# A change to a kernel

A Trainium2 kernel in Tile for eight cores. Each change is traced through the code before it is run; then its result is given, and at the end why.

## The inputs

From the reference program:

~~~python
D_MODEL = 1024
BATCH = 1
SEQ = 256
DEPTH = 1
N_MEM = 256
DA_HEADS = 4
DA_HEAD_DIM = 64
DA_V_DIM = 2 * DA_HEAD_DIM
DA_WIDTH = DA_HEADS * 2 * DA_HEAD_DIM
ROPE_THETA = 10000.0
Q_BLOCK = 128
SSM_WIDTH = 512
SSM_GROUP = 16
SSM_GROUPS = SSM_WIDTH // SSM_GROUP
SSM_STATE = 64
X_HEADS = 4
X_HEAD_DIM = D_MODEL // X_HEADS
N_EXPERTS = 32
TOP_K = 4
D_FF = D_MODEL
SWIGLU_LIMIT = 7.0
SWIGLU_ALPHA = 1.702
MOE_BLOCK = 256
EPS = 1e-6
IN_WIDTH = 3 * DA_WIDTH + SSM_WIDTH + 2 * D_MODEL
IN_SPLITS = (DA_WIDTH, 2 * DA_WIDTH, 3 * DA_WIDTH, 3 * DA_WIDTH + SSM_WIDTH, 3 * DA_WIDTH + SSM_WIDTH + D_MODEL)
kernel_name = 'hybrid_diffattn_s5_moe_encoder_layer'
~~~

The reference program's inputs, by name, type and shape, before any split over the cores:

~~~text
x: bfloat16 [1, 256, 1024]
mem: bfloat16 [1, 256, 1024]
norm_mix_g: bfloat16 [1, 1024]
w_in: bfloat16 [1, 1024, 4096]
lambda_q1: bfloat16 [1, 64]
lambda_k1: bfloat16 [1, 64]
lambda_q2: bfloat16 [1, 64]
lambda_k2: bfloat16 [1, 64]
subln_g: bfloat16 [1, 128]
ssm_a_re: bfloat16 [1, 2, 32, 64]
ssm_a_im: bfloat16 [1, 2, 32, 64]
ssm_log_dt: bfloat16 [1, 2, 32]
ssm_b_re: bfloat16 [1, 2, 32, 64, 16]
ssm_b_im: bfloat16 [1, 2, 32, 64, 16]
ssm_c_re: bfloat16 [1, 2, 32, 16, 64]
ssm_c_im: bfloat16 [1, 2, 32, 16, 64]
ssm_d: bfloat16 [1, 512]
w_glu: bfloat16 [1, 512, 1024]
w_branch_attn: bfloat16 [1, 512, 1024]
w_branch_ssm: bfloat16 [1, 512, 1024]
w_mix_out: bfloat16 [1, 1024, 1024]
norm_cross_g: bfloat16 [1, 1024]
norm_mem_g: bfloat16 [1, 1024]
w_xq: bfloat16 [1, 1024, 1024]
w_xkv: bfloat16 [1, 1024, 2048]
w_xo: bfloat16 [1, 1024, 1024]
norm_ffn_g: bfloat16 [1, 1024]
w_router: bfloat16 [1, 1024, 32]
b_router: bfloat16 [1, 32]
w_e1: bfloat16 [1, 32, 1024, 2048]
b_e1: bfloat16 [1, 32, 2048]
w_e2: bfloat16 [1, 32, 1024, 1024]
b_e2: bfloat16 [1, 32, 1024]
norm_final_g: bfloat16 [1024]
~~~

## The kernel

This version passes the check below. Parts that the changes do not touch are left out, as marked.

~~~python
import math
import numpy as np
from concourse import mybir
import concourse.bass as bass
ACT = mybir.ActivationFunctionType
ALU = mybir.AluOpType
AX = mybir.AxisListType
BF = mybir.dt.bfloat16
F16 = mybir.dt.float16
F32 = mybir.dt.float32
I32 = mybir.dt.int32
ALL8 = ("core_a", "core_b", "hbm")
CAP = 64
RING = 28
OUTSTANDING = 4
NB = ((0, 768), (768, 1024))
def input_shard_spec():
    return {
        "ssm_a_re": (None, None, ALL8, None),
        "ssm_a_im": (None, None, ALL8, None),
        "ssm_log_dt": (None, None, ALL8),
        "ssm_b_re": (None, None, ALL8, None, None),
# ... lines 23 to 39 left out
def kernel(tc, ins, outs):
    nc = tc.nc
    V, S, G, T, D = nc.vector, nc.scalar, nc.gpsimd, nc.tensor, nc.sync
    groups = [list(range(8))]
# ... lines 44 to 49 left out
    with contextlib.ExitStack() as st:
        K = st.enter_context(tc.sbuf_pool(name="K", bufs=1))
# ... lines 52 to 55 left out
        SM = st.enter_context(tc.sbuf_pool(name="SM", bufs=1))
        RG = st.enter_context(tc.sbuf_pool(name="RG", bufs=RING))
        PS = st.enter_context(tc.psum_pool(name="PS", bufs=8))
        def t2(shape, dt, name):
            return P2.tile(shape, dt, name=name, tag="k2")
        def t1(shape, dt, name):
            return P1.tile(shape, dt, name=name, tag="k1")
        def t5(shape, dt, name):
            return P5.tile(shape, dt, name=name, tag="k5")
        def t4(shape, dt, name):
            return P4.tile(shape, dt, name=name, tag="k4")
        def ring(shape, dt, name):
            return RG.tile(shape, dt, name=name, tag="ring")
        def ps(shape, dt, name):
            return PS.tile(shape, dt, name=name, tag="ps")
        def keep(shape, dt, name):
            return K.tile(shape, dt, name=name)
        def small(name, n=4):
            return SM.tile([128, n], F32, name=name)
        ET = mybir.EngineType
# ... lines 76 to 83 left out
        head_s = pid_s // 2
        mhalf = keep([128, 8], F32, "mhalf")
        V.memset(mhalf[:], -0.5)
        vecs = SM.tile([32, 128], BF, name="vecs")
        vecs2 = SM.tile([32, 128], BF, name="vecs2")
        V.memset(vecs[:], 0.0)
        V.memset(vecs2[:], 0.0)
        ones32 = keep([128, 128], F32, "ones32")
        V.memset(ones32[:], 1.0)
        cpi2 = small("cpi2", 1)
        V.memset(cpi2[:], math.pi / 2)
        BX = t2([128, 2, 4, 4, 16], F16, "BX")
        V.memset(BX[:], 0.0)
        CL = t2([128, 3, 4, 4, 16], F16, "CL")
        V.memset(CL[:], 0.0)
        warm = small("warm", 1)
        S.activation(warm[:], mhalf[:, 0:1], ACT.Exp)
        ldt = SM.tile([4, 2], BF, name="ldt")
        id32 = keep([128, 128], F32, "id32")
        G.dma_start(ldt[:], ins["ssm_log_dt"][0].rearrange("d (g s) -> (d g) s", s=2))
        G.dma_start(vecs[4:8, :], ins["ssm_a_re"][0].rearrange("d (g s) p -> (d g) (s p)", s=2))
        G.dma_start(vecs[8:12, :], ins["ssm_a_im"][0].rearrange("d (g s) p -> (d g) (s p)", s=2))
        G.dma_start(vecs[16:24, :], ins["norm_mix_g"][0].rearrange("(k p) -> k p", p=128))
        G.affine_select(id32[:], ones32[:], pattern=[[1, 128]], compare_op=ALU.is_equal, fill=0.0, base=0, channel_multiplier=-1)
        iot = keep([128, 256], F32, "iot")
        G.iota(iot[:], pattern=[[1, 256]], base=0, channel_multiplier=0, allow_small_or_imprecise_dtypes=True)
        G.dma_start(vecs2[3:4, 0:64], ins["ssm_d"][:, :])
        G.dma_start(vecs2[2:3, :], ins["subln_g"][:, :])
# ... lines 112 to 114 left out
        head = pid // 2
        half = pid % 2
        spread = t5([32, 2, 128], F16, "spread")
        quarter = id32[0:32, 0:32].unsqueeze(1)
        V.tensor_copy(spread[:, 0, :].rearrange("p (a r) -> p a r", a=4), quarter.to_broadcast([32, 4, 32]))
        for a_, sign in ((0, -1.0), (1, 1.0)):
            V.tensor_scalar(spread[:, 1, :].rearrange("p (a r) -> p a r", a=4)[:, a_::2, :], quarter.to_broadcast([32, 2, 32]), sign, None, ALU.mult)
        w_in = ins["w_in"]
        def cols(dst, src, c0, n):
            D.dma_start(dst, src[0, :, bass.ds(c0, n)].rearrange("(k p) c -> p k c", p=128))
        wA = ring([128, 2048], BF, "wA")
        wu = wA[:, 0:512].rearrange("p (k c) -> p k c", k=8)
# ... lines 127 to 133 left out
        bre = SM.tile([128, 4, 16], BF, name="bre")
        bim = SM.tile([128, 4, 16], BF, name="bim")
# ... lines 136 to 139 left out
        cre = SM.tile([64, 2, 64], BF, name="cre")
        cim = SM.tile([64, 2, 64], BF, name="cim")
# ... lines 142 to 148 left out
        cols(wgs, w_in, pid_s * 128 + 3072, 128)
        wD = t2([128, 8, 128], BF, "wD")
        wglu, wbs = wD[0:64], wD[64:128]
        for i in range(2):
            D.dma_start(wglu[:, :, 64 * i:64 * i + 64],
                        ins["w_glu"][0, :, bass.ds(pid_s * 64 + 512 * (1 - i), 64)].rearrange("(r p) c -> p r c", p=64))
        wxk = ring([128, 8, 256], BF, "wxk")
        cols(wxk[:], ins["w_xkv"], head_s * 256, 256)
# ... lines 157 to 161 left out
        D.dma_start(wmix[:], ins["w_mix_out"][0].rearrange("(r p i) c -> p r (i c)", p=64, i=2))
        wxo = t2([128, 8, 128], BF, "wxo")[:]
        wxq = ring([128, 8, 256], BF, "wxq")
        D.dma_start(wxq[:], ins["w_xq"][0].rearrange("(k p) c -> p k c", p=128))
        D.dma_start(wxo.rearrange("p (h i) c -> p h (i c)", i=2), ins["w_xo"][0].rearrange("(h p i) c -> p h (i c)", h=4, i=2))
        ech = []
        chunk = {}
        def stream(dst, src):
            d_ = D.dma_start(dst, src)
            ahead = 8 if len(ech) >= 92 else OUTSTANDING
            if len(ech) >= ahead:
                tc.add_manual_dep(d_.ins, ech[-ahead].ins.name,
                                  mybir.DependencyInfo(mybir.DependencyClass.Sync, mybir.DependencyReason.DATA), reason="pace")
            ech.append(d_)
        gown = keep([128, 128], BF, "gown")
        grow = SM.tile([1, 128], BF, name="grow")
        for e in range(4):
            for k in range(8):
                if (e, k) == (1, 0):
                    for (c0, c1), o_ in zip(NB, (0, 768)):
                        w_ = (c1 - c0) // 8
                        D.dma_start(grow[:, c0 // 8:c1 // 8], ins["norm_final_g"][bass.ds(pid_s * w_ + o_, w_)].unsqueeze(0))
                t = ring([128, 2, 1024], BF, "ech")
                for u in range(2):
                    stream(t[:, u, :], ins["w_e1"][0, e, 128 * k:128 * k + 128, 1024 * u:1024 * u + 1024])
                chunk[e, 1, k] = t
        for blk in range(4):
            for pr in range(2):
                pair = (2 * pr, 2 * pr + 1)
                for e in pair:
                    chunk[e, 2, blk] = ring([128, 8, 256], BF, "ech")
                for u in range(2):
                    for e in pair:
                        for f0, f1 in ((4, 6), (6, 8)) if (e, u, blk) == (3, 1, 3) else ((4 * u, 4 * u + 4),):
                            stream(chunk[e, 2, blk][:, f0:f1, :],
                                   ins["w_e2"][0, e, 128 * f0:128 * f1, 256 * blk:256 * blk + 256].rearrange("(f p) d -> p f d", p=128))
        OA = keep([128, 8, 128], F16, "OA")
        YX = keep([128, 8, 256], F16, "YX")
        YG, OS, XO = YX[0:64], YX[64:128], YX
        MH = keep([128, 2064], F32, "MH")
        MG = [MH[0:64, 0:1024].bitcast(F16).rearrange("p (r t) -> p r t", r=8), YX[0:64]]
        HC = MH[:, 1024:1536].bitcast(F16).rearrange("p (r t) -> p r t", r=8)
        HS = MH[:, 2048:2064].rearrange("p (r t) -> p r t", r=8)
        T6f = MH[:, 0:1296].rearrange("p (r t) -> p r t", r=8)
        T6 = T6f.bitcast(F16)
        idb = keep([128, 128], BF, "idb")
        V.tensor_copy(idb[:], id32[:])
        id16 = keep([128, 128], F16, "id16")
        V.tensor_copy(id16[:], id32[:])
        perm = keep([128, 128], F16, "perm")
        V.tensor_copy(perm[:].rearrange("p (c t r) -> p c t r", c=2, t=2),
                      id32[:].rearrange("p (c t r) -> p c t r", c=2, t=2)[:, :, ::-1, :])
        def rms_a(ss, n, width, name):
            a = small(name + "_a", n)
            V.tensor_scalar(a[:], ss, 1.0 / width, 1e-6, ALU.mult, ALU.add)
            r = small(name + "_r", n)
            return a, r
        def rms(ss, n, width, name):
            a, r = rms_a(ss, n, width, name)
            G.tensor_tensor(r[:], a[:], mhalf[:, 0:n], ALU.pow)
            return r
        vp = ps([128, 32], BF, "vp")
        vT = SM.tile([128, 32], F32, name="vT")
        xss = small("xss", 2)
        jk0 = t2([128, 1024], BF, "jk0")
        jk1 = t2([128, 1024], BF, "jk1")
        V.tensor_tensor_reduce(jk1[:], x[:, 0, :], x[:, 0, :], 1.0, 0.0, ALU.mult, ALU.add, xss[:, 0:1])
        V.tensor_copy(vecs[0:4, :].rearrange("r (s p) -> r s p", s=2), ldt[:].unsqueeze(2).to_broadcast([4, 2, 64]))
        T.transpose(vp[:], vecs[:], idb[0:32, 0:32])
        S.activation(jk0[:], x[:, 1, :], ACT.Square, accum_out=xss[:, 1:2])
        V.tensor_copy(vT[:], vp[:])
        dt4 = small("dt4")
        S.activation(dt4[:], vT[:, 0:4], ACT.Exp)
        xr = rms(xss[:], 2, 1024.0, "hn")
        xown = t5([128, 2, 128], BF, "xown")
        G.tensor_copy(xown[:], x[:, :, bass.ds(pid * 128, 128)])
        G.dma_start(vecs2[8:16, :], ins["norm_mem_g"][0].rearrange("(k p) -> k p", p=128))
        G.dma_start(vecs2[0:1, :], ins["norm_cross_g"][:, :])
        G.dma_start(vecs2[1:2, :], ins["norm_ffn_g"][:, :])
        are, aim = vT[:, 4:8], vT[:, 8:12]
# ... lines 242 to 246 left out
        MAGIC = 12582912.0
# ... lines 248 to 251 left out
        cs1 = SM.tile([128, 2, 4], F32, name="cs1")
# ... lines 253 to 255 left out
        rnd = t4([128, 4, 256], F32, "rnd")
        rc = t2([128, 4, 256], F16, "rc")
        rs = t2([128, 4, 256], F16, "rs")
        for j in (2, 3):
            G.tensor_scalar(ph[:, j, :], iot[:], turn[:, j:j + 1], None, ALU.mult)
            G.tensor_scalar(rnd[:, j, :], ph[:, j, :], MAGIC, MAGIC, ALU.add, ALU.subtract)
            G.tensor_tensor(rnd[:, j, :], ph[:, j, :], rnd[:, j, :], ALU.subtract)
        def transposes(src, idn, dt, name):
            pp_ = []
            for q in range(2):
                p = ps([128, 4, 256], dt, name + "_p")
                for kk in range(4):
                    for j in range(2):
                        k = 4 * q + kk
                        T.transpose(p[:, kk, 128 * j:128 * j + 128], src[:, j, 128 * k:128 * k + 128], idn[:])
                pp_.append(p)
            return pp_
        def evac(hT, pp_, gcol, ks, on_dve):
            for k in ks:
                g = gcol[:, k:k + 1]
                p = pp_[k // 4][:, k % 4, :]
                if on_dve:
                    V.tensor_scalar(hT[:, k, :], p, g, None, ALU.mult)
                else:
                    S.activation(hT[:, k, :], p, ACT.Copy, scale=g)
        def warmers(n):
            wp = ps([128, 512], F32, "wp")
            for _ in range(n):
                T.matmul(wp[:], idb[:], iot[:].bitcast(BF), start=True, stop=True)
        def mm8(out, lhs, rhs, n=8):
            for k in range(n):
                T.matmul(out, lhs(k), rhs(k), start=(k == 0), stop=(k == n - 1))
        hnT = t4([128, 8, 256], F16, "hnT")
        xp_ = transposes(x, idb, BF, "x")
        evac(hnT, xp_, vT[:, 16:24], (0, 1, 4), True)
        rdg = t1([128, 2, 128], F32, "rdg")
        for j in range(2):
            V.tensor_scalar(rdg[:, j, :], id32[:], xr[:, j:j + 1], None, ALU.mult)
        evac(hnT, xp_, vT[:, 16:24], (5, 6), True)
        evac(hnT, xp_, vT[:, 16:24], (2, 3, 7), False)
        warmers(4)
        rbp = ps([128, 256], F32, "rbp")
        T.matmul(rbp[:], ones32[:], rdg[:].rearrange("p j t -> p (j t)"), start=True, stop=True)
        RB = SM.tile([128, 256], F32, name="RB")
        S.activation(RB[:], rbp[:], ACT.Copy)
        up = ps([64, 256], F32, "up")
        mm8(up[:], lambda k: wu[:, k, :], lambda k: hnT[:, k, :])
        for j in range(2):
            V.tensor_scalar(ph[:, j, :], iot[:], turn[:, j:j + 1], None, ALU.mult)
# ... lines 305 to 319 left out
        V.tensor_tensor(ci[:], tC[:], den[:], ALU.mult)
        crb = cr[:].unsqueeze(2).to_broadcast([128, 4, 16])
        cib = ci[:].unsqueeze(2).to_broadcast([128, 4, 16])
        u1, u2, u3, u4 = [t5([128, 4, 16], F32, "u%d" % i) for i in range(4)]
        V.tensor_tensor(u1[:], crb, bre[:], ALU.mult)
        V.tensor_tensor(u2[:], cib, bim[:], ALU.mult)
        V.tensor_tensor(u3[:], crb, bim[:], ALU.mult)
        V.tensor_tensor(u4[:], cib, bre[:], ALU.mult)
        for g in range(4):
            gp, g2 = g // 2, g % 2
            sl = slice(64 * g2, 64 * g2 + 64)
            dst = BX[:].rearrange("q c (d a) g h -> q c d a g h", d=2)
            uu = [t[:].rearrange("q (d a) h -> q d a h", d=2) for t in (u1, u2, u3, u4)]
            V.tensor_tensor(dst[sl, 0, :, gp, g, :], uu[0][sl, :, gp, :], uu[1][sl, :, gp, :], ALU.subtract)
            V.tensor_tensor(dst[sl, 1, :, gp, g, :], uu[2][sl, :, gp, :], uu[3][sl, :, gp, :], ALU.add)
        kp = ps([128, 2, 256], F32, "kp")
        mm8(kp[:, 0, :], lambda k: wk[:, k, :], lambda k: hnT[:, k, :])
        bbp = ps([64, 8, 128], F16, "bbp")
        for i in range(8):
            T.transpose(bbp[:, i, :], BX[:, i // 4, i % 4, :, :].rearrange("q g h -> q (g h)"), id16[:])
        BB = t2([64, 8, 128], F16, "BB")
        BBv, bbv = [t[:].rearrange("q (c d a) n -> q d c (a n)", c=2, d=2) for t in (BB, bbp)]
        S.activation(BBv[:, 0], bbv[:, 0], ACT.Copy)
        uT = t5([64, 256], F16, "uT")
        V.tensor_tensor(uT[:], up[:], RB[0:64, :], ALU.mult)
        bu = [t2([128, 4, 256], F16, "bu%d" % c) for c in range(2)]
        bps = {}
        def b_of(d):
            for c in range(2):
                bp = ps([128, 2, 256], F32, "bp")
                for gp in range(2):
                    T.matmul(bp[:, gp, :], BB[:, c * 4 + d * 2 + gp, :], uT[:], start=True, stop=True)
                bps[d, c] = bp
        b_of(0)
# ... lines 354 to 360 left out
        b_of(1)
        mm8(kp[:, 1, :], lambda k: wq[:, k, :], lambda k: hnT[:, k, :])
        vp_ = ps([128, 2, 128], F32, "vp_")
        for j in range(2):
            mm8(vp_[:, j, :], lambda k: hnT[:, k, 128 * j:128 * j + 128], lambda k: wv[:, k, :])
        rtp = ps([128, 2, 256], F32, "rtp")
        for c in range(2):
            T.matmul(rtp[:, c, :], spread[:, c, :], rope32[:, c, :], start=True, stop=True)
        S.activation(ph[:, 2:4, :], rnd[:, 2:4, :], ACT.Abs)
        rope = t2([128, 2, 256], F16, "rope")
        S.activation(rope[:], rtp[:], ACT.Copy)
        S.activation(rs[:, 2:4, :], rnd[:, 2:4, :], ACT.Sin, scale=-tw)
        S.activation(rc[:, 2:4, :], ph[:, 2:4, :], ACT.Sin, bias=cpi2[:], scale=-tw)
        for c in range(2):
            S.activation(bu[c][:, 2:4, :], bps[1, c][:], ACT.Copy)
        ropeR = t2([128, 2, 256], F32, "ropeR")
        for i in range(2):
            G.tensor_tensor(ropeR[:, i, :], rope[:, i, :], RB[:], ALU.mult)
        own_q = bass.ds(half * 128, 128)
        kqa = [t5([128, n], F16, "kqa") for n in (256, 128)]
        kqb = [t5([128, n], F16, "kqb") for n in (256, 128)]
        S.activation(kqa[0][:], kp[:, 0, :], ACT.Copy)
        S.activation(kqa[1][:], kp[:, 1, own_q], ACT.Copy)
# ... lines 384 to 389 left out
        for i, c0 in enumerate((0, 256)):
            n = 256 - 128 * i
            T.matmul(kqp[:, c0:c0 + n], perm[:], kqa[i][:], start=True, stop=True)
            S.activation(kqb[i][:], kqp[:, c0:c0 + n], ACT.Copy)
        def rope_apply(i, sl, n, name):
            a, b = [t1([128, n], F32, name + "_ab") for _ in range(2)]
            o = t5([128, n], F16, name)
            G.tensor_tensor(a[:], kqa[i][:], ropeR[:, 0, sl], ALU.mult)
            G.tensor_tensor(b[:], kqb[i][:], ropeR[:, 1, sl], ALU.mult)
            G.tensor_tensor(o[:], a[:], b[:], ALU.add)
            return o
        for g in range(4):
            gp, g2 = g // 2, g % 2
            sl = slice(64 * g2, 64 * g2 + 64)
            dst = CL[:].rearrange("q v (d a) g h -> q v d a g h", d=2)
            cs_ = cp[:].rearrange("q c (d a h) -> q c d a h", d=2, a=2)
            S.activation(dst[sl, 0, :, gp, g, :], cs_[sl, 0, :, gp, :], ACT.Copy)
            S.activation(dst[sl, 1:3, :, gp, g, :], cs_[sl, :, :, gp, :], ACT.Copy, scale=-1.0)
        S.activation(warm[:], rc[:, 2, 0:1], ACT.Tanh)
        vt = t5([128, 2, 128], F16, "vt")
        for j in range(2):
            S.activation(vt[:, j, :], vp_[:, j, :], ACT.Copy, scale=xr[:, j:j + 1])
        mss = small("mss", 2)
        for j in range(2):
            jk = t2([128, 1024], BF, "jkm")
            S.activation(jk[:], mem[:, j, :], ACT.Square, accum_out=mss[:, j:j + 1])
        zri = t4([128, 2, 4, 256], F16, "zri")
        zr, zi = zri[:, 0], zri[:, 1]
# ... lines 418 to 420 left out
        def ssm_in(d):
            sl = slice(2 * d, 2 * d + 2)
            m1, m2, m3, m4 = ms[d]
            V.tensor_tensor(m1[:], rc[:, sl, :], bu[0][:, sl, :], ALU.mult)
            V.tensor_tensor(m2[:], rs[:, sl, :], bu[1][:, sl, :], ALU.mult)
            V.tensor_tensor(m1[:], m1[:], m2[:], ALU.add)
            E4 = G if d == 1 else V
            E4.tensor_tensor(m4[:], rs[:, sl, :], bu[0][:, sl, :], ALU.mult)
            V.tensor_tensor(m3[:], rc[:, sl, :], bu[1][:, sl, :], ALU.mult)
            V.tensor_tensor(m3[:], m3[:], m4[:], ALU.subtract)
        def ssm_scan(d):
            m1, m2, m3, m4 = ms[d]
            for src, z in ((m1, zr), (m3, zi)):
                for gp in range(2):
                    j = 2 * d + gp
                    i_, o_ = src[:, gp, :], z[:, j, :]
                    if d == 1:
                        i_, o_ = i_[:, ::-1], o_[:, ::-1]
                    V.tensor_tensor_scan(o_, mag[:, j:j + 1].to_broadcast([128, 256]), i_, 0.0, ALU.mult, ALU.add)
        def ssm_out(d):
            nonlocal n_left
            sl = slice(2 * d, 2 * d + 2)
            for i, (a, z, v) in enumerate(((rc, zr, 0), (rs, zi, 1), (rc, zi, 2), (rs, zr, 2))):
                pr = ms[d][i]
                V.tensor_tensor(pr[:], a[:, sl, :], z[:, sl, :], ALU.mult)
                for gp in range(2):
                    n_left -= 1
                    T.matmul(yp[:], CL[:, v, 2 * d + gp, :, :].rearrange("q g h -> q (g h)"), pr[:, gp, :],
                             start=(n_left == 15), stop=(n_left == 0))
        ssm_in(0)
        ssm_scan(0)
        ssm_in(1)
        kT = rope_apply(0, slice(0, 256), 256, "kT")
        qT = rope_apply(1, own_q, 128, "qT")
        vT2 = SM.tile([128, 32], F32, name="vT2")
        V.tensor_copy(vT2[:], vp2[:])
        dg = t5([64, 64], F16, "dg")
        V.tensor_scalar(dg[:], id32[0:64, 0:64], vT2[0:64, 3:4], None, ALU.mult)
        lq = SM.tile([64, 2], F32, name="lq")
        V.tensor_tensor(lq[:], vT2[0:64, 16:18], vT2[0:64, 18:20], ALU.mult)
        ssm_out(0)
        T.matmul(yp[:], dg[:], uT[:], start=False, stop=False)
        lsp = ps([128, 2], F32, "lsp")
        T.matmul(lsp[:], ones32[0:64, :], lq[:], start=True, stop=True)
        sps = []
        for c in range(2):
            sp = ps([128, 256], F32, "sp")
            T.matmul(sp[:], qT[64 * c:64 * c + 64, :], kT[64 * c:64 * c + 64, :], start=True, stop=True)
            sps.append(sp)
        mx = small("mx", 2)
        Z = small("Z", 2)
        Pc = [t5([128, 256], F16, "Pc%d" % c) for c in range(2)]
        ssm_scan(1)
        warmers(3)
        ssm_out(1)
        def paired(out, lhs, rhs, n):
            for k in range(n):
                for i in range(2):
                    T.matmul(out[64 * i:64 * i + 64, :], lhs(k)[:, i::2], rhs(k), start=(k == 0), stop=(k == n - 1))
        def gate_of(w, name):
            p = ps([128, 256], F32, name + "_p")
            paired(p, lambda k: w[:, k, :], lambda k: hnT[:, k, :], 8)
            return p
        gap = gate_of(wga, "ga")
        gsp = gate_of(wgs, "gs")
        warmers(6)
        sg = [t1([128, 256], F32, n) for n in ("tga", "tgs")]
        with tc.collective(replica_groups=groups, shared_outs=[t[:] for t in (OA, YX, MH)], sems=8) as cc:
            sem = list(cc.sems)
            def gather(i, dst, src):
                cc.remote_dma_broadcast_einops(dst, src, remote_sem=sem[i], repeat="R p f -> S p R f")
                cc.wait_inc(sem[i], 16, acquire=[dst])
            for c in range(2):
                V.reduce_max(mx[:, c:c + 1], sps[c][:], AX.X)
            V.tensor_scalar(mx[:], mx[:], -0.125, None, ALU.mult)
            y2 = t1([64, 256], F32, "y2")
            S.activation(y2[:], yp[:], ACT.Square, scale=math.sqrt(0.044715))
            V.scalar_tensor_tensor(y2[:], y2[:], 1.0, yp[:], ALU.add, ALU.mult)
            def exp_of(c):
                S.activation(Pc[c][:], sps[c][:], ACT.Exp, bias=mx[:, c:c + 1], scale=0.125, accum_out=Z[:, c:c + 1])
            exp_of(0)
            S.activation(y2[:], y2[:], ACT.Tanh, scale=math.sqrt(2.0 / math.pi))
            gy = t5([64, 256], F16, "gy")
            V.scalar_tensor_tensor(gy[:], y2[:], 1.0, yp[:], ALU.add, ALU.mult)
            gather(1, YG, gy[:])
            exp_of(1)
            ls = small("ls", 2)
            S.activation(ls[:], lsp[:], ACT.Exp)
            nlam = small("nlam", 1)
            V.tensor_scalar(nlam[:], ls[:, 1:2], ls[:, 0:1], -0.2, ALU.subtract, ALU.add)
            mn = t4([128, 2, 1024], F16, "mn")
            V.reciprocal(Z[:], Z[:])
            V.tensor_tensor(Z[:, 1:2], Z[:, 1:2], nlam[:], ALU.mult)
            w1 = t1([128, 256], F32, "w1")
            V.tensor_scalar(w1[:], Pc[0][:], Z[:, 0:1], None, ALU.mult)
            wa = t5([128, 256], F16, "wa")
            V.scalar_tensor_tensor(wa[:], Pc[1][:], Z[:, 1:2], w1[:], ALU.mult, ALU.add)
            mr = rms(mss[:], 2, 1024.0, "mn")
            S.activation(mn[:, 0, :], mem[:, 0, :], ACT.Copy, scale=mr[:, 0:1])
            wtp = ps([128, 2, 128], F16, "wtp")
            for j in range(2):
                T.transpose(wtp[:, j, :], wa[:, 128 * j:128 * j + 128], id16[:])
            wT = t5([128, 2, 128], F16, "wT")
            V.tensor_copy(wT[:], wtp[:])
            warmers(2)
# ... lines 526 to 528 left out
            for j in range(2):
                T.matmul(op[:], wT[:, j, :], vt[:, j, :], start=(j == 0), stop=(j == 1))
            ojunk = t5([128, 128], F32, "ojunk")
            oss = small("oss", 1)
            S.activation(ojunk[:], op[:], ACT.Square, accum_out=oss[:])
            for th in sg:
                S.activation(th[:], th[:], ACT.Tanh, scale=0.5)
            V.tensor_scalar(mn[:, 1, :], mem[:, 1, :], mr[:, 1:2], None, ALU.mult)
            orr = rms(oss[:], 1, 128.0, "or")
            on = t5([128, 128], F16, "on")
            V.tensor_scalar(on[:], op[:], orr[:, 0:1], 0.4, ALU.mult, ALU.mult)
            glp = ps([128, 256], F32, "glp")
            mm8(glp[:], lambda k: wglu[:, k, :], lambda k: YG[:, k, :])
            gth = t1([128, 256], F32, "gth")
            S.activation(gth[64:128], glp[0:64], ACT.Tanh, scale=0.25)
            osT = t5([128, 256], F16, "osT")
            otp = ps([128, 128], F16, "otp")
            T.transpose(otp[:], on[:], id16[:])
            oT = t5([128, 128], F16, "oT")
            V.scalar_tensor_tensor(osT[64:128], gth[64:128], 1.0, glp[64:128], ALU.add, ALU.mult)
            gather(2, OS, osT[64:128])
            V.tensor_scalar(oT[:], otp[:], vT2[:, 2:3], None, ALU.mult)
            gather(0, OA[:], oT[:])
            mnT = t4([128, 8, 256], F16, "mnT")
            mp_ = transposes(mn, id16, F16, "mn")
            evac(mnT, mp_, vT2[:, 8:16], (0, 2, 4, 6), True)
            evac(mnT, mp_, vT2[:, 8:16], (1, 3, 5, 7), False)
            xkT = SM.tile([128, 2, 256], F16, name="xkT")
            for m in range(2):
                p = ps([128, 256], F32, "xkp")
                mm8(p[:], lambda k: wxk[:, k, 128 * m:128 * m + 128], lambda k: mnT[:, k, :])
                S.activation(xkT[:, m, :], p[:], ACT.Copy)
            bap = ps([128, 256], F32, "bap")
            paired(bap, lambda h: wba[:, h, :], lambda h: OA[:, 2 * h:2 * h + 2, :], 4)
            V.scalar_tensor_tensor(sg[0][:], sg[0][:], 1.0, bap[:], ALU.add, ALU.mult)
            bsp = ps([128, 256], F32, "bsp")
            paired(bsp, lambda k: wbs[:, k, :], lambda k: OS[:, k, :], 8)
            V.scalar_tensor_tensor(sg[1][:], sg[1][:], 1.0, bsp[:], ALU.add, ALU.mult)
            mg_ = t5([128, 256], F16, "mg_")
            V.scalar_tensor_tensor(mg_[:], sg[1][:], 0.125, sg[0][:], ALU.mult, ALU.add)
            for i in range(2):
                cc.remote_dma_broadcast_einops(MG[i], mg_[64 * i:64 * i + 64, :], remote_sem=sem[3], repeat="R p f -> S p R f")
            cc.wait_inc(sem[3], 32, acquire=MG)
            xv = SM.tile([128, 2, 256], F16, name="xv")
            for j in range(2):
                p = ps([128, 256], F32, "xvp")
                mm8(p[:], lambda k: mnT[:, k, 128 * j:128 * j + 128], lambda k: wxv[:, k, :])
                S.activation(xv[:, j, :], p[:], ACT.Copy)
            warmers(5)
            tri = keep([128, 128], F16, "tri")
            G.affine_select(tri[:], ones32[:], pattern=[[1, 128]], compare_op=ALU.is_gt, fill=0.0, base=0, channel_multiplier=-1)
            ones16 = keep([128, 128], F16, "ones16")
            G.memset(ones16[:], 1.0)
            onesb = keep([128, 1], BF, "onesb")
            G.memset(onesb[:], 1.0)
            wr = SM.tile([128, 32], BF, name="wr")
            G.dma_start(wr[:], ins["w_router"][0])
            brt = SM.tile([128, 32], BF, name="brt")
            G.dma_start(brt[:], ins["b_router"][0:1, :].to_broadcast([128, 32]))
            be1 = SM.tile([16, 4, 128], BF, name="be1")
            G.dma_start(be1[:], ins["b_e1"][0].rearrange("e (f p) -> f e p", p=128))
            be2 = keep([4, 1024], BF, "be2")
            G.dma_start(be2[:], ins["b_e2"][0])
            hp = ps([128, 256], F32, "hp")
            for j in range(2):
                T.matmul(hp[:, 128 * j:128 * j + 128], xown[:, j, :], id16[:], start=(j == 0), stop=False)
            for k in range(8):
                for i in range(2):
                    T.matmul(hp[:], wmix[:, k, 128 * i:128 * i + 128], MG[i][:, k, :], start=False, stop=(k == 7 and i == 1))
            warmers(4)
            hm8 = t2([128, 4, 256], F16, "hm8")
            def sumsq_cols(src, dst, name):
                q = t5([128, 256], BF, name + "_sq")
                S.activation(q[:], src, ACT.Square)
                p = ps([128, 2], F32, name + "_sp")
                for j in range(2):
                    T.matmul(p[:, j:j + 1], q[:, 128 * j:128 * j + 128], onesb[:, 0:1], start=True, stop=True)
                V.tensor_copy(dst, p[:])
            V.tensor_scalar(hm8[:, 0, :], hp[:], vT2[:, 0:1], None, ALU.mult)
            V.tensor_copy(hm8[:, 1:4, :], hm8[:, 0:1, :].to_broadcast([128, 3, 256]))
            cc.remote_dma_broadcast_einops(HC, hm8[:].rearrange("p a (b f) -> p (a b) f", b=2), remote_sem=sem[4],
                                           rearrange="R p S f -> S p R f")
            cc.wait_inc(sem[4], 16, acquire=[HC])
            hss = SM.tile([128, 2], F32, name="hss")
            sumsq_cols(hp[:], hss[:], "hs")
            hT = SM.tile([128, 256], F32, name="hT")
            S.activation(hT[:], hp[:], ACT.Copy)
            gather(7, HS, hss[:])
            iot16 = keep([128, CAP], F16, "iot16")
            G.tensor_scalar(iot16[:], iot[:, 0:CAP], 1.0, None, ALU.add)
            epst = small("epst", 1)
            G.memset(epst[:], 1e-6)
            sel16 = keep([16, 2, 8, 64], F16, "sel16")
            G.affine_select(sel16[:].rearrange("p w f s -> p (w f) s"), ones16[0:16, 0:1].unsqueeze(2).to_broadcast([16, 16, 64]),
                            pattern=[[1, 16], [0, 64]], compare_op=ALU.is_equal, fill=0.0, base=0, channel_multiplier=-1)
            css = SM.tile([128, 2], F32, name="css")
            V.tensor_reduce(css[:], HS.rearrange("p r t -> p t r"), AX.X, ALU.add)
            csh = SM.tile([128, 1], F32, name="csh")
            V.tensor_copy(csh[:], css[:, bass.ds(half, 1)])
            crr = rms(csh[:], 1, 1024.0, "cr")
            twos = keep([4, 2, 2, 64], F16, "twos")
            G.memset(twos[:], 2.0)
            sel2 = keep([4, 2, 2, 64], F16, "sel2")
            G.affine_select(sel2[:].rearrange("p a b s -> p (a b) s"), twos[:].rearrange("p a b s -> p (a b) s"),
                            pattern=[[1, 4], [0, 64]], compare_op=ALU.is_equal, fill=0.0, base=0, channel_multiplier=-1)
            H2M = t4([128, 2, 1024], F16, "H2M")
            G.memset(H2M[:], 0.0)
            warmers(8)
            xqp = ps([128, 2, 128], F32, "xqp")
            for m in range(2):
                mm8(xqp[:, m, :], lambda k: wxq[:, k, 128 * m:128 * m + 128], lambda k: HC[:, k, :])
            xqT = t5([128, 2, 128], F16, "xqT")
            V.tensor_copy(xqT[:], xqp[:])
            csc = SM.tile([128, 2], F32, name="csc")
            V.tensor_scalar(csc[:, 0:1], crr[:], 1.0 / 16, None, ALU.mult)
            V.tensor_scalar(csc[:, 1:2], crr[:], -1.0 / 16, None, ALU.mult)
            warmers(2)
            xsp = ps([128, 256], F32, "xsp")
            for m in range(2):
                T.matmul(xsp[:], xqT[:, m, :], xkT[:, m, :], start=(m == 0), stop=(m == 1))
            xm = SM.tile([128, 2], F32, name="xm")
            V.reduce_max(xm[:, 0:1], xsp[:], AX.X)
            V.tensor_tensor(xm[:, 0:1], xm[:, 0:1], csc[:, 1:2], ALU.mult)
            xP = t5([128, 256], F16, "xP")
            S.activation(xP[:], xsp[:], ACT.Exp, bias=xm[:, 0:1], scale=csc[:, 0:1], accum_out=xm[:, 1:2])
            S.activation(warm[:], css[:, 0:1], ACT.Sqrt)
            V.reciprocal(xm[:, 1:2], xm[:, 1:2])
            V.tensor_scalar(xP[:], xP[:], xm[:, 1:2], None, ALU.mult)
            warmers(5)
            xtp = ps([128, 2, 128], F16, "xtp")
            for j in range(2):
                T.transpose(xtp[:, j, :], xP[:, 128 * j:128 * j + 128], id16[:])
            xPT = t5([128, 2, 128], F16, "xPT")
            V.tensor_copy(xPT[:], xtp[:])
            xop = ps([128, 2, 128], F32, "xop")
            for m in range(2):
                for j in range(2):
                    T.matmul(xop[:, m, :], xv[:, j, m::2], xPT[:, j, :], start=(j == 0), stop=(j == 1))
            xoT = t5([128, 256], F16, "xoT")
            V.tensor_copy(xoT[:], xop[:].rearrange("p m q -> p (m q)"))
            gather(5, XO[:], xoT[:])
            warmers(13)
            h2p = ps([128, 256], F32, "h2p")
            for k in range(8):
                h_, m = k // 2, k % 2
                T.matmul(h2p[:], wxo[:, k, :], XO[:, 2 * h_:2 * h_ + 2, 128 * m:128 * m + 128], start=(k == 0), stop=(k == 7))
            h2 = SM.tile([128, 256], F32, name="h2")
            V.tensor_tensor(h2[:], h2p[:], hT[:], ALU.add)
            hf = t5([128, 256], F16, "hf")
            V.tensor_scalar(hf[:], h2[:], vT2[:, 1:2], None, ALU.mult)
            msgf = SM.tile([128, 162], F32, name="msg")
            msg = msgf[:].bitcast(F16)
            warmers(3)
            tp6 = ps([128, 2, 128], F16, "tp6")
            lp6 = ps([128, 2, 32], F32, "lp6")
            hq = t5([128, 256], BF, "hq")
            S.activation(hq[:], h2[:], ACT.Square)
            for j in range(2):
                T.transpose(tp6[:, j, :], hf[:, 128 * j:128 * j + 128], id16[:])
                T.matmul(lp6[:, j, :], hf[:, 128 * j:128 * j + 128], wr[:], start=True, stop=True)
            S.activation(msg[:, 0:256], tp6[:].rearrange("p j d -> p (j d)"), ACT.Copy)
            hsp = ps([128, 2], F32, "hsp")
            for j in range(2):
                T.matmul(hsp[:, j:j + 1], hq[:, 128 * j:128 * j + 128], onesb[:, 0:1], start=True, stop=True)
            V.tensor_copy(msg[:, 256:320], lp6[:].rearrange("p j e -> p (j e)"))
            V.tensor_copy(msgf[:, 160:162], hsp[:])
            gather(6, T6f, msgf[:])
            h2tp = ps([128, 2, 128], F32, "h2tp")
            for j in range(2):
                T.transpose(h2tp[:, j, :], h2[:, 128 * j:128 * j + 128], id32[:])
            V.tensor_copy(H2M[:, :, bass.ds(pid * 128, 128)], h2tp[:])
            gnp = ps([128, 128], F32, "gnp")
            T.matmul(gnp[:], ones16[0:1, :], grow[:], start=True, stop=True)
            S.activation(gown[:], gnp[:], ACT.Copy)
            btp = ps([128, 4, 16], F32, "btp")
            for e in range(4):
                T.matmul(btp[:, e, :], be1[:, e, :], idb[0:16, 0:16], start=True, stop=True)
            be1T = SM.tile([128, 4, 16], F32, name="be1T")
            S.activation(be1T[:], btp[:], ACT.Copy)
            warmers(11)
        fss = SM.tile([128, 2], F32, name="fss")
        V.tensor_reduce(fss[:], T6f[:, :, 160:162].rearrange("p r t -> p t r"), AX.X, ALU.add)
        frr = SM.tile([128, 2], F32, name="frr")
        S.activation(frr[:], fss[:], ACT.Sqrt, bias=epst[:], scale=1.0 / 1024.0)
        lgp = ps([128, 2, 32], F32, "lgp")
        for rr in range(8):
            T.matmul(lgp[:].rearrange("p j e -> p (j e)"), id16[:], T6[:, rr, 256:320], start=(rr == 0), stop=(rr == 7))
        V.reciprocal(frr[:], frr[:])
        lg = SM.tile([128, 2, 32], F32, name="lg")
        top = SM.tile([128, 2, 8], F32, name="top")
        nmax = SM.tile([128, 2], F32, name="nmax")
        mask = SM.tile([128, 2, 4], F16, name="mask")
        gate = SM.tile([128, 2, 4], F32, name="gate")
        gz = SM.tile([128, 2], F32, name="gz")
        g4 = SM.tile([128, 2, 4], F32, name="g4")
        own_e = bass.ds(pid * 4, 4)
        for j in range(2):
            V.scalar_tensor_tensor(lg[:, j, :], lgp[:, j, :], frr[:, j:j + 1], brt[:], ALU.mult, ALU.add)
# ... lines 727 to 731 left out
        pp = ps([128, 2, 4], F32, "pp")
        T.matmul(pp[:, 0, :], tri[:], mask[:, 0, :], start=True, stop=True)
        T.matmul(pp[:, 1, :], tri[:], mask[:, 1, :], start=True, stop=False)
        T.matmul(pp[:, 1, :], ones16[:], mask[:, 0, :], start=False, stop=True)
        cntp = ps([128, 4], F32, "cntp")
        for j in range(2):
            T.matmul(cntp[:], ones16[:], mask[:, j, :], start=(j == 0), stop=(j == 1))
        posm = SM.tile([128, 2, 4], F32, name="posm")
        V.scalar_tensor_tensor(posm[:], pp[:], 1.0, mask[:], ALU.add, ALU.mult)
        SG = t1([128, 2, 4, CAP], F16, "SG")
        SW = t1([128, 2, 4, CAP], F16, "SW")
        xs = t4([128, 8, 4 * CAP], F16, "xs")
        def select(pr):
            for e in (2 * pr, 2 * pr + 1):
                for j in range(2):
                    V.tensor_scalar(SG[:, j, e, :], iot16[:], posm[:, j, e:e + 1], frr[:, j:j + 1], ALU.is_equal, ALU.mult)
        def gather_x(pr):
            for q in range(4):
                p = ps([128, 2, 2 * CAP], F32, "xsg")
                for kk in range(2):
                    for j in range(2):
                        T.matmul(p[:, kk, :], T6[:, 2 * q + kk, 128 * j:128 * j + 128],
                                 SG[:, j, 2 * pr:2 * pr + 2, :].rearrange("p e s -> p (e s)"), start=(j == 0), stop=(j == 1))
                (V.tensor_copy if q % 2 else S.copy)(xs[:, 2 * q:2 * q + 2, 2 * CAP * pr:2 * CAP * pr + 2 * CAP], p[:])
# ... lines 756 to 760 left out
        cnt = SM.tile([1, 8], I32, name="cnt")
        V.tensor_copy(cnt[:, 0:4], cntp[0:1, :])
        V.reduce_max(cnt[:, 4:5], cntp[0:1, :], AX.X)
        V.tensor_scalar(nmax[:], top[:, :, 0], -1.0, None, ALU.mult)
        for j in range(2):
# ... lines 766 to 773 left out
        CW = SM.tile([128, 2, 256], F16, name="CW")
        def combine_weights():
            wtg = ps([128, 2, 256], F16, "wtg")
            for pr in range(2):
                for j in range(2):
                    T.transpose(wtg[:, pr, 128 * j:128 * j + 128], SW[:, j, 2 * pr:2 * pr + 2, :].rearrange("p e s -> p (e s)"), id16[:])
            S.activation(CW[:], wtg[:], ACT.Copy)
        OVER_ENGINES = (ET.PE, ET.Activation, ET.DVE, ET.Pool, ET.SP)
        def overflow_pass(e, it, bf, basef):
            iob, oh, sw, cw, xo, act, gt, th, l1, yo, wts, hb, wk_, zero = bf
            one = bass.ds(e, 1)
            yq = [h[0:64].rearrange("p f s -> p (f s)") for h in hb]
            V.tensor_scalar(iob[:], iot16[:], basef[:, bass.ds(it, 1)], None, ALU.add)
            for j in range(2):
                V.tensor_scalar(oh[:, j, :], iob[:], posm[:, j, one], None, ALU.is_equal)
# ... lines 789 to 794 left out
            for w in range(2):
                T.matmul(hb[w][:], be1[:, one, :].rearrange("p a q -> p (a q)"), sel16[:, w, :, :], start=True, stop=False)
            wt = wts[0]
            with tc.For_i(0, 8, 1) as k:
                G.dma_start(wt[:], ins["w_e1"][0, one, bass.ds(k * 128, 128), :].rearrange("a p c -> (a p) c"))
                for j in range(2):
# ... lines 801 to 831 left out
        def overflow():
            with tc.If(worst > CAP):
# ... lines 834 to 839 left out
                basef = SM.tile([128, 4], F32, name="basef")
# ... lines 841 to 884 left out
        def token_first():
            sp = ps([128, 2, 128], F32, "sp")
            for i in range(2):
                T.matmul(sp[64:128, i, :], acts[3][:, 6 + i, :], id16[:], start=True, stop=True)
            S.activation(aS[64:128], sp[64:128], ACT.Copy, scale=0.5)
        def token_second():
            tp = ps([128, 2, 256], F32, "tpt")
            for i in range(2):
                T.matmul(tp[:, i, :], aS[64:128, i, :], CW[64:128, 1, :], start=True, stop=True)
            V.tensor_copy(aT[:], tp[:])
        def second(blk, pr, middle=None, at=4):
            cs = slice(256 * blk, 256 * blk + 256)
            yp2 = ps([128, 256], F32, "yp2")
            T.matmul(yp2[:], sel2[:, pr, :, :].rearrange("p b s -> p (b s)"), be2[:, cs], start=True, stop=False)
            for f in range(8):
                if f == at and middle:
                    middle()
                for i, e in enumerate((2 * pr, 2 * pr + 1)):
                    if (e, blk) != (3, 3) or f < 6:
                        T.matmul(yp2[64 * i:64 * i + 64, :], acts[e][:, f, :], chunk[e, 2, blk][:, f, :], start=False,
                                 stop=(f == (5 if (e, blk) == (3, 3) else 7)))
            S.activation(ys[pr][:, cs], yp2[:], ACT.Copy, scale=0.5)
        def total(blk):
            cs = slice(256 * blk, 256 * blk + 256)
            cp = [ps([128, 256], F32, "cmb") for _ in range(2)]
            for j in range(2):
                for pr in range(2):
                    T.matmul(cp[j][:], CW[:, pr, 128 * j:128 * j + 128], ys[pr][:, cs], start=(pr == 0), stop=(pr == 1))
                V.tensor_tensor(part[0][:, j, cs], cp[j][:], H2M[:, j, cs], ALU.add)
        last = []
        def last_first():
            last.extend(ps([128, 256], F32, "cmb") for _ in range(2))
            for j in range(2):
                T.matmul(last[j][:], id16[:], H2M[:, j, 768:1024], start=True, stop=False)
        def last_pair(pr):
            for j in range(2):
                T.matmul(last[j][:], CW[:, pr, 128 * j:128 * j + 128], ys[pr][:, 768:1024], start=False, stop=(pr == 1))
        def last_total():
            for f in range(2):
                for j in range(2):
                    T.matmul(last[j][:], aT[:, f, 128 * j:128 * j + 128], chunk[3, 2, 3][:, 6 + f, :], start=False, stop=False)
            for j in (1, 0):
                T.matmul(last[j][:], CW[:, 1, 128 * j:128 * j + 128], ys[1][:, 768:1024], start=False, stop=True)
                (V.tensor_copy if j else S.copy)(part[1][:, j, :], last[j][:])
# ... lines 929 to 943 left out
        fbf = SM.tile([128, 36], F32, name="fb")
        fb = fbf[:, 0:32].bitcast(F16).rearrange("p (j f) -> p j f", j=2)
        with tc.collective(replica_groups=groups, shared_outs=[R7[0][:], R7[1][:], F8a[:], F8bf[:]], sems=4) as cc:
            sems = list(cc.sems)
            def send(n):
                cc.remote_dma_broadcast_einops(R7[n][:], part[n][:], remote_sem=sems[n], rearrange="R p j (S f) -> S p R j f")
                cc.wait_inc(sems[n], 16, acquire=[R7[n][:]])
            def sum_of(n):
                w_ = 32 if n else 96
                rp = ps([128, 2, w_], F32, "rp")
                for r in range(8):
                    T.matmul(rp[:], id16[:], R7[n][:, r, :, :], start=(r == 0), stop=(r == 7))
                return rp
# ... lines 957 to 973 left out
            def middle():
                last_first()
                total(2)
# ... lines 977 to 984 left out
            cc.remote_dma_broadcast_einops(F8a[:], fa[:].rearrange("p j f -> p (j f)"), remote_sem=sems[2], repeat="R p f -> S p R f")
            cc.wait_inc(sems[2], 16, acquire=[F8a[:]])
            next(n0)
            rp1 = sum_of(1)
            next(norm_of(1, rp1))
            cc.remote_dma_broadcast_einops(F8bf[:], fbf[:], remote_sem=sems[3], repeat="R p f -> S p R f")
            cc.wait_inc(sems[3], 16, acquire=[F8bf[:]])
        ess = SM.tile([128, 2], F32, name="ess")
        V.tensor_reduce(ess[:], F8bf[:, :, 32:36].rearrange("p r (t k) -> p t r k", t=2), AX.XY, ALU.add)
# ... lines 994 to 998 left out
        def scale_out(eng, j, n, r0, r1):
            w_ = 32 if n else 96
            src = (F8b if n else F8a)[:, r0:r1, w_ * j:w_ * j + w_]
            o = ot[:, j, 768 * n + w_ * r0:768 * n + w_ * r1].rearrange("p (r f) -> p r f", f=w_)
            if eng is S:
                S.activation(o, src, ACT.Copy, scale=err[:, j:j + 1])
            else:
                V.tensor_scalar(o, src, err[:, j:j + 1], None, ALU.mult)
# ... lines 1007 to 1017 left out
~~~

## The check

Each version is built for the chip and then run in the instruction-level simulator with its race detector on. The run must end, and the outputs must be finite and agree with the reference within bounds. A version can fail by a data race, a semaphore race, a deadlock, NaN or inf, wrong values, a read of memory that it has not written, or a refusal by the build. The simulator fills memory that was never written with NaN and refuses most reads of bytes that still belong to an earlier tile. Tile gives a tile its slot at its first write; tiles of one tag take their slots in the order in which the code first writes them, while other ready work may be reordered; a deadlock over slots is found when the kernel is built.

## Change 1, to the kernel above

~~~diff
--- before.py
+++ after.py
@@ -198,10 +198,10 @@
         OA = keep([128, 8, 128], F16, "OA")
         YX = keep([128, 8, 256], F16, "YX")
         YG, OS, XO = YX[0:64], YX[64:128], YX
-        MH = keep([128, 2064], F32, "MH")
+        MH = keep([128, 1544], F32, "MH")
         MG = [MH[0:64, 0:1024].bitcast(F16).rearrange("p (r t) -> p r t", r=8), YX[0:64]]
-        HC = MH[:, 1024:1536].bitcast(F16).rearrange("p (r t) -> p r t", r=8)
-        HS = MH[:, 2048:2064].rearrange("p (r t) -> p r t", r=8)
+        HCf = MH[:, 1024:1544].rearrange("p (r t) -> p r t", r=8)
+        HC = HCf.bitcast(F16)
         T6f = MH[:, 0:1296].rearrange("p (r t) -> p r t", r=8)
         T6 = T6f.bitcast(F16)
         idb = keep([128, 128], BF, "idb")
@@ -485,7 +485,7 @@
         gsp = gate_of(wgs, "gs")
         warmers(6)
         sg = [t1([128, 256], F32, n) for n in ("tga", "tgs")]
-        with tc.collective(replica_groups=groups, shared_outs=[t[:] for t in (OA, YX, MH)], sems=8) as cc:
+        with tc.collective(replica_groups=groups, shared_outs=[t[:] for t in (OA, YX, MH)], sems=7) as cc:
             sem = list(cc.sems)
             def gather(i, dst, src):
                 cc.remote_dma_broadcast_einops(dst, src, remote_sem=sem[i], repeat="R p f -> S p R f")
@@ -596,24 +596,20 @@
                 for i in range(2):
                     T.matmul(hp[:], wmix[:, k, 128 * i:128 * i + 128], MG[i][:, k, :], start=False, stop=(k == 7 and i == 1))
             warmers(4)
-            hm8 = t2([128, 4, 256], F16, "hm8")
-            def sumsq_cols(src, dst, name):
-                q = t5([128, 256], BF, name + "_sq")
-                S.activation(q[:], src, ACT.Square)
-                p = ps([128, 2], F32, name + "_sp")
-                for j in range(2):
-                    T.matmul(p[:, j:j + 1], q[:, 128 * j:128 * j + 128], onesb[:, 0:1], start=True, stop=True)
-                V.tensor_copy(dst, p[:])
-            V.tensor_scalar(hm8[:, 0, :], hp[:], vT2[:, 0:1], None, ALU.mult)
-            V.tensor_copy(hm8[:, 1:4, :], hm8[:, 0:1, :].to_broadcast([128, 3, 256]))
-            cc.remote_dma_broadcast_einops(HC, hm8[:].rearrange("p a (b f) -> p (a b) f", b=2), remote_sem=sem[4],
-                                           rearrange="R p S f -> S p R f")
+            hm8f = keep([128, 8, 65], F32, "hm8")
+            hm8 = hm8f[:].bitcast(F16)
+            hsq = t5([128, 256], BF, "hsq")
+            S.activation(hsq[:], hp[:], ACT.Square)
+            hsp1 = ps([128, 2], F32, "hsp1")
+            for j in range(2):
+                T.matmul(hsp1[:, j:j + 1], hsq[:, 128 * j:128 * j + 128], onesb[:, 0:1], start=True, stop=True)
+            V.tensor_scalar(hm8[:, 0:2, 0:128], hp[:].rearrange("p (b f) -> p b f", b=2), vT2[:, 0:1], None, ALU.mult)
+            V.tensor_copy(hm8[:, 2:8, 0:128].rearrange("p (a b) f -> p a b f", b=2), hm8[:, 0:2, 0:128].unsqueeze(1).to_broadcast([128, 3, 2, 128]))
+            V.tensor_copy(hm8f[:, :, 64].rearrange("p (a b) -> p a b", b=2), hsp1[:].unsqueeze(1).to_broadcast([128, 4, 2]))
+            cc.remote_dma_broadcast_einops(HC, hm8, remote_sem=sem[4], rearrange="R p S f -> S p R f")
             cc.wait_inc(sem[4], 16, acquire=[HC])
-            hss = SM.tile([128, 2], F32, name="hss")
-            sumsq_cols(hp[:], hss[:], "hs")
             hT = SM.tile([128, 256], F32, name="hT")
             S.activation(hT[:], hp[:], ACT.Copy)
-            gather(7, HS, hss[:])
             iot16 = keep([128, CAP], F16, "iot16")
             G.tensor_scalar(iot16[:], iot[:, 0:CAP], 1.0, None, ALU.add)
             epst = small("epst", 1)
@@ -621,10 +617,8 @@
             sel16 = keep([16, 2, 8, 64], F16, "sel16")
             G.affine_select(sel16[:].rearrange("p w f s -> p (w f) s"), ones16[0:16, 0:1].unsqueeze(2).to_broadcast([16, 16, 64]),
                             pattern=[[1, 16], [0, 64]], compare_op=ALU.is_equal, fill=0.0, base=0, channel_multiplier=-1)
-            css = SM.tile([128, 2], F32, name="css")
-            V.tensor_reduce(css[:], HS.rearrange("p r t -> p t r"), AX.X, ALU.add)
             csh = SM.tile([128, 1], F32, name="csh")
-            V.tensor_copy(csh[:], css[:, bass.ds(half, 1)])
+            V.tensor_reduce(csh[:], HCf[:, :, 64], AX.X, ALU.add)
             crr = rms(csh[:], 1, 1024.0, "cr")
             twos = keep([4, 2, 2, 64], F16, "twos")
             G.memset(twos[:], 2.0)
@@ -636,7 +630,7 @@
             warmers(8)
             xqp = ps([128, 2, 128], F32, "xqp")
             for m in range(2):
-                mm8(xqp[:, m, :], lambda k: wxq[:, k, 128 * m:128 * m + 128], lambda k: HC[:, k, :])
+                mm8(xqp[:, m, :], lambda k: wxq[:, k, 128 * m:128 * m + 128], lambda k: HC[:, k, 0:128])
             xqT = t5([128, 2, 128], F16, "xqT")
             V.tensor_copy(xqT[:], xqp[:])
             csc = SM.tile([128, 2], F32, name="csc")
@@ -651,7 +645,7 @@
             V.tensor_tensor(xm[:, 0:1], xm[:, 0:1], csc[:, 1:2], ALU.mult)
             xP = t5([128, 256], F16, "xP")
             S.activation(xP[:], xsp[:], ACT.Exp, bias=xm[:, 0:1], scale=csc[:, 0:1], accum_out=xm[:, 1:2])
-            S.activation(warm[:], css[:, 0:1], ACT.Sqrt)
+            S.activation(warm[:], csh[:], ACT.Sqrt)
             V.reciprocal(xm[:, 1:2], xm[:, 1:2])
             V.tensor_scalar(xP[:], xP[:], xm[:, 1:2], None, ALU.mult)
             warmers(5)
~~~

### Trace

1. The diff, in its order.
- `MH` goes from `[128, 2064]` to `[128, 1544]` F32, pool K.
- `HCf` is new: `MH[:, 1024:1544]` as `[128, 8, 65]` F32. `HC` becomes its F16 view `[128, 8, 130]`. `HS` goes.
- The first collective takes `sems=7` instead of 8.
- `hm8` moves from tag k2 to a K tile `hm8f` `[128, 8, 65]` F32, with an F16 view. `sumsq_cols` is inlined as `hsq` (k5) and `hsp1` (ps). The sums ride in f32 column 64. `hss` and `gather(7, HS, ...)` go.
- `css` goes, and `csh` is now a reduce over `HCf[:, :, 64]`.
- The `xqp` matmuls read `HC[:, k, 0:128]`.
- `warm` reads `csh[:]` instead of `css[:, 0:1]`.

2. Bounds and space. `HCf` covers 1024 + 8·65 = 1544 words, exactly the end of `MH`. `T6f` ends at 1296, inside it. MG[0] takes words 0:1024 on partitions 0–63, so it does not touch HC. `MH` shrinks by 520 words, 2080 bytes per partition. `hm8f` adds 8·65·4 = 2080 bytes. K is unchanged in total, and SM loses `hss` and `css`. There is no space fault.

3. Semaphores. The remaining indices are gather(1), gather(2), gather(0), `sem[3]` with 32, `sem[4]` with 16, gather(5) and gather(6). The highest is 6, so a list of 7 suffices. The only wait on index 7 was inside `gather(7, ...)`, removed together with its send. `sem[4]` still gets one broadcast and one `wait_inc(sem[4], 16, acquire=[HC])`. No wait is left without its increment.

4. Is every byte of the source written before it is sent? Row S of `hm8f` is 65 words: f16 columns 0:128 are words 0:64, and word 64 is f16 columns 128:130. `V.tensor_scalar(hm8[:, 0:2, 0:128], hp[:]...)` fills rows 0 and 1. The copy into `hm8[:, 2:8, 0:128]`, seen as `[128, 3, 2, 128]`, fills rows 2–7: a=0 gives rows 2 and 3, a=2 gives rows 6 and 7. The third copy writes word 64 of all eight rows from `[128, 4, 2]`. Nothing in the 8·65 words stays unwritten, and Tile tracks the three writes to this tile before the DMA.

5. Operand legality. The scale reads PSUM as its only tensor and writes SBUF, with `vT2[:, 0:1]` as per-partition scalar. The second copy is SBUF to SBUF, with source rows 0–1 and target rows 2–7 disjoint, so the overlap hazard the Trainium skill gives in "VectorE: DVE Perf Modes" for 2-port copies does not arise. It has a partition dim and three free dims, the source with a zero step. The third copy reads fp32 PSUM with a zero step and writes fp32 with a 65-word step; the start, word 64, is 4-byte aligned. Every partition comes from dim 0.

6. Do the values land in the right rows? Formerly `"p a (b f) -> p (a b) f"` gave row S = 2a + b half b of the tokens. Now the rows of parity b again hold `hp[:, 128b:128b+128]`: S=0 half 0, S=3 half 1, S=7 half 1. `hsp1[:, j]` comes from `hsq[:, 128*j:128*j+128]` as the stationary operand against ones, so partition p holds the sum over this core's 128 features for token 128j + p. The copy puts `hsp1[:, b]` into word 64 of row 2a + b. The receiver `S` thus gets, in row r, core r's partial sum for its own half.

7. The receiving side. `csh` sums `HCf[:, r, 64]` over r = 0..7, words 1088, 1153, ... 1543. This equals the old `css[:, half]`, since `half = pid % 2` matches the row parity. Input and output are fp32, `[128, 8]` to `[128, 1]`. The acquire names `HC`, the F16 view whose 130 columns include these words; `T6f` is likewise acquired and read as `T6`. The matmuls use `HC[:, k, 0:128]`, which leaves the raw sum bytes out of the contraction.

8. Can `gather(6, T6f, msgf[:])` from a peer overwrite sums not yet read? Words 1088, 1153, 1218 and 1283 lie below 1296, so this is a new overlap; `HS` at 2048 had none. The chain on the reading core is `csh` → `crr` → `csc` → `xm` and `xP` → `xPT` → `xop` → `xoT` → `gather(5, XO[:], xoT[:])`. A peer sends gather(6) only after `h2p` reads `XO`, past its wait for 16 on `sem[5]`, which needs all senders. Then `h2` → `hf` → `tp6` → `msg`. The reduce precedes every arriving T6 byte, by data and by semaphore. The matmul reads of HC use the same chain through `xqT` and `xsp`. `warm` reads the private tile `csh`, so it adds no late read of MH.

9. PSUM and pools. `hsp1` takes the place of `hs_sp` in ps order, after `hp` and the wp of `warmers(4)`; it is released by the third copy, which waits only on its two matmuls. Both matmuls use start=True on separate columns of one bank and nothing accumulates there, so clearing the bits is harmless, as "PSUM — Partial Sum Buffer" in the Trainium skill says of groups that do not accumulate. `hsq` keeps the k5 place of `hs_sq`. k2 loses one tenant, which removes a demand for a slot. Square on ScalarE and the scale on VectorE both read `hp`; Tile serialises two engines on one bank.

10. Does sending fp32 bytes under an F16 label matter? Columns 128:130 of a row are halves of an fp32 sum; the low half can by chance be a NaN pattern in F16. The send is F16 to F16 with no cast, which moves bytes. The receiver reads those bytes only through `HCf` as fp32. The messages of `msgf` and `fbf` go out under an F32 label, so they do not settle this. The printed lines show no instruction that does arithmetic on these halves as F16. A finiteness test on DMA payloads by label would object, but nothing shown states one, so the point stays as residual risk.

11. Leftover names. In the printed lines, `sumsq_cols`, `HS`, `hss` and `css` have no use after the diff. Lines left out could hold one and are not judged. `hsp1` differs from the later `hsp`, and `hm8` is a fresh name in K.

12. Weighing. No step gave a fault. The riskiest new access is the reduce over `HCf[:, :, 64]` in words that T6 later overwrites; `gather(5, XO[:], xoT[:])`, which depends on `csh`, closes it. The F16 label on fp32 bytes is the remaining doubt and would show as NaN or inf on the way. The forecast is that the version passes.

Verdict before the run: it passes the check (chance of passing: 77 in 100).

### Result

The version produced NaN or inf.

~~~text
concourse.bass_interp.WorkerFailure: Worker process crashed during simulation: 1 (exit code 1), 2 (exit code 1), 4 (exit code 1), 5 (exit code 1), 6 (exit code 1), 7 (exit code 1), 8 (exit code 1)
Worker 1 raised bass_rust.NonfiniteError: hm8_968 has 3 nan elements, 0.018028846153846156%
(The other workers' errors are in this exception's `raised`, and on stderr.)
~~~

## Trying a fix

Step 10 named this fault. The 3 NaN elements are 0.018028846153846156% of 16640 = 128 · 130, one F16 receiver row of `hm8`, where only columns 128:130, an fp32 sum's halves, can hold such patterns. The send needs an F32 label on both ends.

~~~diff
--- before.py
+++ after.py
@@ -607,6 +607,6 @@
             V.tensor_copy(hm8[:, 2:8, 0:128].rearrange("p (a b) f -> p a b f", b=2), hm8[:, 0:2, 0:128].unsqueeze(1).to_broadcast([128, 3, 2, 128]))
             V.tensor_copy(hm8f[:, :, 64].rearrange("p (a b) -> p a b", b=2), hsp1[:].unsqueeze(1).to_broadcast([128, 4, 2]))
-            cc.remote_dma_broadcast_einops(HC, hm8, remote_sem=sem[4], rearrange="R p S f -> S p R f")
-            cc.wait_inc(sem[4], 16, acquire=[HC])
+            cc.remote_dma_broadcast_einops(HCf, hm8f[:], remote_sem=sem[4], rearrange="R p S f -> S p R f")
+            cc.wait_inc(sem[4], 16, acquire=[HCf])
             hT = SM.tile([128, 256], F32, name="hT")
             S.activation(hT[:], hp[:], ACT.Copy)
~~~

Both ends are now `[128, 8, 65]` F32 over the same bytes. Word 64 is a finite sum; a packed word of two F16 values is NaN or inf in F32 only if its upper F16 has all exponent bits set, which finite data never has. `msgf` already travels this way. Counts and space are unchanged. A hidden fault may remain in the overlap of `HCf` with `T6f`, which the chain through `gather(5, XO[:], xoT[:])` should order. Chance of passing: 90 in 100.

The patched version passed the check.

The run confirms that the F32 label on both ends clears the message and that no second fault hid behind it, the overlap of `HCf` with `T6f` included; the patched version was not run on a chip. The patch only quiets the check: the send moves the same bytes, and the sums were read through `HCf` before it too. It gives up nothing of the change, and no other printed send needs mending.

## Why change 1 failed

The rule that decides the case is drawn from the message, whose count fits one receiver's F16 row, and from the patched run, which changed only the label: the check tests the source of a send that only moves bytes, as this one does, for finite values under the dtype that the send names. The low half of an fp32 sum holds mantissa bits, and about 1 pattern in 32 reads as inf or NaN in F16.

Before the change `hm8` held F16 values alone, and the sums went out as F32 from `hss` by `gather(7, HS, hss[:])`.

On a chip the copy has equal dtypes and moves bytes, and the sums are used only through `HCf`: only the checker objects.

The trace in hindsight. Step 10 went wrong. It found the exact hazard, "the low half can by chance be a NaN pattern in F16", then left it as "residual risk" because "nothing shown states" a finiteness test on DMA payloads. The stated check demands no NaN or inf, and the step never counted the odds. At about 1 in 32 per low half, if the bits are evenly spread, 128 partitions in each row make a hit close to certain.

The step also set aside the best printed evidence. `gather(6, T6f, msgf[:])` carries mixed F16 values and fp32 sums, and so does the send of `fbf`; both go out under the F32 view although `msg` and `fb` exist as F16 views. That pattern did not prove the rule, but it showed which label is safe for such a payload. The patched version takes that label and passes. Step 12 repeated the doubt, named NaN or inf as its form, and still forecast a pass.

Step 8 holds: the overlap with `T6f` is closed by the chain through `gather(5, XO[:], xoT[:])`.

To carry over. When a change packs fp32 words into an F16 buffer and sends it, check which dtype the send names: about one low half in 32 reads as inf or NaN in F16, while finite F16 pairs stay finite when labelled fp32.
